# A change to a kernel

A Trainium2 kernel in raw Bass. Each change is traced through the code before it is run; then its result is given, and at the end why.

## The inputs

From the reference program:

~~~python
D_MODEL = 1024
BATCH = 1
SEQ = 512
DEPTH = 2
N_MIXERS = 2
EPS = 1e-6
ATTN_HEADS = 16
ATTN_KV_HEADS = 4
ATTN_HEAD_DIM = D_MODEL // ATTN_HEADS
ATTN_GROUP = ATTN_HEADS // ATTN_KV_HEADS
WINDOW = 128
BLOCK = 128
ROPE_THETA = 500000.0
ROPE_DIM = ATTN_HEAD_DIM // 4
Q_W = ATTN_HEADS * ATTN_HEAD_DIM
KV_W = ATTN_KV_HEADS * ATTN_HEAD_DIM
MEM_LEN = 256
MEM_HEADS = 4
MEM_HEAD_DIM = 128
MEM_W = MEM_HEADS * MEM_HEAD_DIM
LRU_WIDTH = D_MODEL
LRU_BLOCKS = 8
LRU_BLOCK_DIM = LRU_WIDTH // LRU_BLOCKS
LRU_C = 8.0
CONV_WIDTH = 4
CONV_LEFT = (CONV_WIDTH - 1) // 2
ATTN_IN_W = Q_W + 2 * KV_W + MEM_W
LRU_IN_W = 2 * LRU_WIDTH + MEM_W
MIX_OUT_W = Q_W + MEM_W
D_FF = 4 * D_MODEL
NEG = -1e30
GRID_W = 64
WIN_H_MAX = 8
WIN_W = 16
COL_BLOCK = 16
COL_SLAB = 32
NA_HEADS = 8
NA_HEAD_DIM = 64
NA_WIDTH = NA_HEADS * NA_HEAD_DIM
GLA_HEADS = 4
GLA_DK = 64
GLA_DV = 128
GLA_QK_WIDTH = GLA_HEADS * GLA_DK
GLA_V_WIDTH = GLA_HEADS * GLA_DV
GLA_GATE_RANK = 16
GLA_TAU = 16.0
def setup_inputs(seed=0):
    out = dict(first_inputs(seed))
    for name, value in second_inputs(seed + 1).items():
        if name != "x":
            out[name + "_2"] = value
    return out
def setup_inputs(seed=0):
    import zlib
    import numpy as np
    out = dict(_drawn_inputs(seed))
    spreads = {}
    factors = {'mem_norm': 7.019,
     'attn_sinks': 8.0,
     'lru_ba': 36.867,
     'lru_bx': 8.0,
     'ffn1_norm_2': 4.528,
     'na_rpb_2': 3.245,
     'na_gain_2': 16.299,
     'gla_gain_2': 27.004,
     'ffn2_norm_2': 6.389,
     'b_gate_f_2': 2.939,
     'b_gate_b_2': 2.746}
    for name, (base, spread) in spreads.items():
        noise = np.random.default_rng([zlib.crc32(name.encode()), seed]).standard_normal(out[name].shape)
        drawn = base * np.exp(spread * noise) if base else spread * noise
        out[name] = __import__('jax').numpy.asarray(drawn.astype(out[name].dtype))
    for name, factor in factors.items():
        out[name] = (out[name] * factor).astype(out[name].dtype)
    return out
~~~

## The kernel

This version passes the check below. Parts that the changes do not touch are left out, as marked.

~~~python
import itertools
import math
import numpy as np
import concourse.bass as bass
from concourse import mybir
F32 = mybir.dt.float32
F32R = mybir.dt.float32r
I32 = mybir.dt.int32
U8 = mybir.dt.uint8
ALU = mybir.AluOpType
ACT = mybir.ActivationFunctionType
AX_X = mybir.AxisListType.X
P = 128
D = 1024
DT = D // P
S = 512
SB = S // P
# ... lines 18 to 22 left out
WIN_HEADS, WIN_KV, WIN_GROUP, WIN_D = 16, 4, 4, 64
# ... lines 24 to 29 left out
NA_HEADS, NA_D = 8, 64
GLA_HEADS, GLA_DK, GLA_DV = 4, 64, 128
GLA_TAU = 16.0
NEG = -1e30
SLAB_T = 16
# ... lines 35 to 49 left out
    def __init__(self, name, kind, slabs, tiles, blocks, layer=None, group=None, norm=None, next_norm=None, src=None,
                 alpha=None, last=False, tile0=0):
        self.name, self.kind, self.slabs, self.tiles, self.blocks = name, kind, slabs, tiles, blocks
# ... lines 53 to 56 left out
        self.last = last
def plan():
    ph = []
    norm = 0
    for l in range(DEPTH):
        if l == 0:
            ph.append(Phase("in1_0", "proj", 8, 16, 2, norm=norm, layer=0))
            for m in range(DEPTH):
                ph.append(Phase(f"memk{m}", "memory", 2, 16, 2, layer=m))
                ph.append(Phase(f"memv{m}", "memory", 2, 16, 1, layer=m))
            ph.append(Phase("out1_0", "resid", 8, 12, 1, src="mix", alpha=1.0, last=True, next_norm=norm + 1, layer=0))
# ... lines 68 to 102 left out
NORMS = 12
MID = 4
def gained(n):
    return n - (n > MID)
BY_NAME = {_p.name: _p for _p in PHASES}
MEM_SLAB = BY_NAME["memk0"].at["slab"]
MEM_SLABS = 8
IN_TILES = (10, 8, 0, 2, 4, 6, 12, 14)
GATED_TILES = (12, 13, 14, 15, 8, 9, 10, 11, 16, 17, 18, 19, 0, 1, 4, 5, 20, 21, 22, 23, 2, 3, 6, 7)
NEAR_BLOCKS = ((16, 17), (18, 19)) + ((),) * 6
# ... lines 113 to 119 stand in the diff
PRODUCTS = [(None, None), (0, 0), (0, 1)] + [(s, None) for s in range(1, NSTEP)]
NPROD = len(PRODUCTS)
LAST_OF = [max(j for j, (t, _) in enumerate(PRODUCTS) if t == s) for s in range(NSTEP)]
GLINK = 2
SPREAD = (4, 5, 2, 3)
def level_bank(j, half):
    return 2 * ((2 * j + half + 2 * (j == NPROD - 1)) % 3)
def level_products(H, d):
    if H <= 64:
# ... lines 129 to 132 left out
def program(nc, a, out):
    def sem(name):
        return nc.alloc_semaphore(name)
    base = 16512
    KB = 1024
# ... lines 138 to 143 left out
    w_raw = at("w_raw", [2, SLAB_T * P], F32, o_raw)
    w_hi = at("w_hi", [2, SLAB_T * P], F32R, o_spl)
    w_lo = at("w_lo", [2, SLAB_T * P], F32R, o_spl + 16 * KB)
# ... lines 147 to 158 left out
    mixA_hi = at("mixA_hi", [12, S], F32R, o_big + 32 * KB)
    mixA_lo = at("mixA_lo", [12, S], F32R, o_big + 56 * KB)
# ... lines 161 to 174 left out
    vtok_w = at("vtok_w", [SB, WIN_KV * WIN_D], F32, o_big + 20 * KB)
# ... lines 176 to 195 left out
    nk = at("nk", [4, S], F32, o_big + 56 * KB)
# ... lines 197 to 215 left out
    ident = const("ident", [P])
# ... lines 217 to 225 left out
    tmp = const("tmp", [2, S])
# ... lines 227 to 232 left out
    esink = const("esink", [2, 4])
    rowsum = const("rowsum", [2, 4])
    den = const("den", [4])
    rec = const("rec", [4])
# ... lines 237 to 242 left out
    nsink = const("nsink", [WIN_HEADS])
# ... lines 244 to 248 left out
    gmid = esink[:].rearrange("p u (d f) -> p u d f", d=2)
# ... lines 250 to 252 left out
    mid_sq, mid_ss = tmp[:, 0, :], tmp[:, 1, :]
    ps = nc.alloc_psum_tensor("ps", [P, 8, BANK], F32)
# ... lines 255 to 292 left out
    hid_ready = sem("hid_ready")
    s_ready = sem("s_ready")
    s_read = sem("s_read")
    mx_done = sem("mx_done")
    nm_ready = sem("nm_ready")
    sm_ready = sem("sm_ready")
    exp_done = sem("exp_done")
    esink_done = sem("esink_done")
    pt_psum = sem("pt_psum")
# ... lines 302 to 307 stand in the diff
    ot_hi = sem("ot_hi")
    ot_ready = sem("ot_ready")
    rope_step = sem("rope_step")
    rope_sc = sem("rope_sc")
    rope_in = sem("rope_in")
    rope_t = sem("rope_t")
    rope_u = sem("rope_u")
    rope_done = sem("rope_done")
    vt_psum = sem("vt_psum")
# ... lines 317 to 401 left out
    def window_units():
        us = []
        for pair, half, b in itertools.product(range(2), range(2), range(SB)):
            u = Unit()
            kbs = [k for k in (b - 1, b, b + 1) if 0 <= k < SB]
            u.nk, u.d, u.kind, u.wide, u.nh, u.s_bank = len(kbs), WIN_D, "window", True, 4, 0
            k0 = kbs[0] * P
            heads = [(g, 2 * half + i) for g in range(2) for i in range(2)]
            u.q = [proj[g * WIN_D:(g + 1) * WIN_D, pair * 4 + i, b * P:(b + 1) * P] for g, i in heads]
            u.k = [proj[g * WIN_D:(g + 1) * WIN_D, 8 + pair, k0:k0 + u.nk * P] for g, i in heads]
# ... lines 412 to 424 stand in the diff
        us = []
        q0, nh = ((12, 4), (16, 2))[l]
        hi, lo, t0 = ((mixA_hi, mixA_lo, 8), (mixM_hi, mixM_lo, 0))[l]
        for b, h0 in itertools.product(range(SB), range(0, MEM_HEADS, nh)):
            u = Unit()
            u.nk, u.d, u.kind, u.layer, u.nh = MEM // P, MEM_D, "memory", l, nh
            u.q = [proj[:, q0 + h0 + i, b * P:(b + 1) * P] for i in range(nh)]
            u.k = [mk[l][:, h0 + i, :] for i in range(nh)]
            u.mask, u.scale = None, MEM_D ** -0.5
            u.v = [[mv[l][:, kb, (h0 + i) * MEM_D:(h0 + i + 1) * MEM_D] for i in range(nh)] for kb in range(2)]
            u.s_bank, u.pt_bank, u.o_bank, u.ot_bank = ((0, 4, 2, 3), (4, 5, 6, 6))[l]
            u.wide, u.o_col, u.ot_col = False, 0, 256 * l
            u.last, u.ntile = True, nh
            u.hi = [hi[:, t0 + h0:t0 + h0 + nh, b * P:(b + 1) * P]]
            u.lo = [lo[:, t0 + h0:t0 + h0 + nh, b * P:(b + 1) * P]]
            us.append(u)
        return us
    def near_units(l):
        us = []
        for half in range(2):
            for j in range(NCB):
                c0 = j * CB + NA_OFF[j]
                u = Unit()
                u.nk, u.d, u.kind, u.j, u.half, u.nh, u.s_bank = 2, NA_D, "near", j, half, 4, 0
                u.q, u.k = [], []
                for h in (half * 4 + i for i in NEAR_ORDER):
                    lo = NA_D * (h % 2)
                    u.q.append(nq[lo:lo + NA_D, h // 2, j * P:(j + 1) * P])
                    u.k.append(nk[lo:lo + NA_D, h // 2, :].rearrange("p (r c) -> p r c", c=COLS)
# ... lines 454 to 458 left out
                u.v = [[vtok_n[:, j, kb, (half * 4 + i) * NA_D:(half * 4 + i + 1) * NA_D] for i in NEAR_ORDER]
                       for kb in range(2)]
                u.pt_bank, u.o_bank, u.ot_bank = 2, 4, 5
                u.wide, u.o_col, u.ot_col = False, 0, 0
                u.last, u.ntile, u.nf = half == 1, 4, NCB * l + j
                u.hi = [mixN_hi[:, t, j * P:(j + 1) * P] for t in range(4)]
                u.lo = [mixN_lo[:, j, t, :] for t in range(4)]
                us.append(u)
        return us
    SECTIONS = {"window": window_units() + memory_units(0), "mem1": memory_units(1),
                "near0": near_units(0), "near1": near_units(1)}
    un = fin = 0
    for name, us in SECTIONS.items():
# ... lines 472 to 476 left out
    def score_sb(u):
        if u.n < 2:
            return sc_first[u.n][:]
        rows = sc_n if u.kind == "near" else sc_m if u.kind == "memory" and u.layer else sc
        return rows[:, u.n % 2, :, 0:u.nk * P]
    def turned(u):
        if u.kind == "memory" and u.layer:
            return pt_m[:, u.n % 2].rearrange("p b h k -> p b (h k)")
        return (pt_n if u.kind == "near" else pt)[:, u.n % 2, 0:u.nk, :]
    def turned_ps(u):
        if u.nh == 2:
            return ps[:, u.pt_bank, :].rearrange("p (b c) -> p b c", b=u.nk)
        return ps[:, u.pt_bank:u.pt_bank + u.nk, :]
    def score_ps(u):
        if u.wide:
            return ps[:, 0:4, :].rearrange("p (g b) k -> p g (b k)", g=2)[:, :, 0:2 * u.nk * P]\
                .rearrange("p g (h k) -> p g h k", h=2)
        return ps[:, u.s_bank:u.s_bank + u.nh // 2, :].rearrange("p b (h k) -> p (b h) k", h=2)
# ... lines 495 to 505 left out
        half = len(pieces) // 2
# ... lines 507 to 535 left out
    def _(sp):
# ... lines 537 to 543 left out
        sp.dma_start(ident[:], a["ident"]).then_inc(const_in, 16)
        sp.dma_start(na_mask[:], a["na_mask"]).then_inc(const_in, 16)
        for p in PHASES:
            w = p.tiles * P
            if p.name == "in1_1":
                sp.wait_ge(o_psum, SECTIONS["window"][-1].n + 1)
# ... lines 550 to 568 left out
    def _(pool):
# ... lines 570 to 573 left out
        for step, half in enumerate((4, 2, 1)):
# ... lines 575 to 577 left out
        def rope_halves(n):
# ... lines 579 to 583 left out
            t0 = ROPE_TILES[2 * n]
            for lane in (0, WIN_D):
                for to, src in ((lane, lane + 8), (lane + 8, lane)):
                    pool.dma_start(rope_r[to:to + 8, :, :], proj[src:src + 8, t0:t0 + 2, :]).then_inc(rope_in, 16)
# ... lines 588 to 593 left out
        def squares(n, wait, own=DT):
# ... lines 595 to 697 left out
        for p in PHASES:
            if p.name == "out1_1":
                n = gained(MIX_NEXT)
                squares(n, lambda m: pool.wait_ge(evac, 3 * m + half_out(0, 0)), 4)
                for b in range(4):
                    pool.wait_ge(half_sq, b + 1)
                    pool.wait_ge(ssq_ready, 4 + b + DT * n)
                    pool.tensor_tensor(ssq[:], ssq[:], tmp[:, b % 2, :], ALU.add).then_inc(ssq_ready, 1)
# ... lines 706 to 721 left out
    def _(pe):
# ... lines 723 to 789 left out
        def first_out(q, k0, k1):
            s = MEM_SLAB + MEM_SLABS + q
            if k0 == 0:
                pe.wait_ge(lo_done, s + 1)
                if q == 0:
                    pe.wait_ge(evac, EV0 + Q * s)
                    pe.wait_ge(ot_ready, SECTIONS["window"][15].f + 1)
# ... lines 797 to 819 left out
        def near_out(p):
            l, s0 = p.layer - 2, p.at["slab"] + 2
            by_row = dict(j=NCB, r=ROWS)
            pe.wait_ge(ot_ready, SECTIONS[f"near{l}"][-1].f + 1)
# ... lines 824 to 838 left out
        def memory_slab(n):
            s, l, part = MEM_SLAB + n, n // 4, n % 4
# ... lines 841 to 854 left out
            pe.wait_ge(lo_done, MEM_SLAB + 4 * l + 4)
# ... lines 856 to 866 left out
        def scores(u):
            if u.n:
                pe.wait_ge(s_read, u.n)
            if u.kind == "memory" and u.layer == 0:
                pe.wait_ge(evac, EV0 + Q * (MEM_SLAB + 4))
# ... lines 872 to 879 left out
        def turn_probs(u):
            pe.wait_ge(exp_done, u.n + 1)
            if u.kind == "window" and u.nk == 3:
                pe.wait_ge(evac, EV0 + Q * (MEM_SLAB + sum(m < u.n for m in MEM_UNITS)))
            if u.n:
                pe.wait_ge(pt_ready, u.n)
            for kb in range(u.nk):
                for i in range(u.nh):
                    last = pe.transpose(turned_ps(u)[:, kb, i * P:(i + 1) * P],
                                        score_sb(u)[:, i, kb * P:(kb + 1) * P], ident[:])
            last.then_inc(pt_psum, 1)
        def weigh(u):
            pe.wait_ge(pt_ready, u.n + 1)
            if u.n:
                pe.wait_ge(o_ready, u.n)
            for i in range(u.nh):
                for kb in range(u.nk):
# ... lines 897 to 902 stand in the diff
            else:
                pe.wait_ge(o_ready, u.n + 1)
            if u.f:
                pe.wait_ge(ot_ready, u.f)
            for t in range(u.ntile):
                last = pe.transpose(ps[:, u.ot_bank, u.ot_col + t * P:u.ot_col + (t + 1) * P],
                                    out_row(u)[:, t * P:(t + 1) * P], ident[:])
            last.then_inc(ot_psum, 1)
        def attention(us):
            for u in us[:2]:
                if us is not SECTIONS["window"]:
                    scores(u)
            for n, u in enumerate(us):
                turn_probs(u)
                if n + 2 < len(us):
# ... lines 918 to 928 stand in the diff
            turn_out(us[-1])
            first_out(1, 6, 8)
            pe.wait_ge(ot_ready, us[-1].f + 1)
        def half_slab(s, b, bank, ready=None):
            for k in range(DT):
                if ready is not None:
                    pe.wait_ge(xg_ready, ready + k + 1)
                t = (b * DT + k) * P
# ... lines 937 to 941 left out
        def gated(p):
            l, s0 = p.layer - 2, p.at["slab"]
            us = SECTIONS[f"near{l}"]
# ... lines 945 to 954 left out
            def levels(j):
# ... lines 956 to 961 left out
                for half in range(2):
# ... lines 963 to 969 left out
                    heads = [(slice(GLA_DK * n, GLA_DK * (n + 1)), ps[:, level_bank(j, half) + n, :]) for n in range(2)]
                    if j == 0:
                        for b in range(SB):
                            cols = slice(b * P, (b + 1) * P)
                            for rows, to in heads:
                                last = pe.matmul(to[:, cols], gqk[rows, 2 + half, cols], gqk[rows, half, cols],
                                                 start=True, stop=True)
                    else:
                        for c0, s0_, t0, w in level_products(STEPS[s], d):
                            for rows, to in heads:
                                last = pe.matmul(to[:, c0:c0 + w], dec[rows, s % 3, 1, half, s0_:s0_ + P],
                                                 dec[rows, s % 3, 0, half, t0:t0 + w], start=True, stop=True)
                    last.then_inc(a_psum, 1)
            def turn_gated():
                pe.wait_ge(evac, EV0 + Q * (s0 + 6))
                for half in range(2):
                    pe.wait_ge(a_read, places + 2 * (NPROD - 2) + half)
                    for b in range(2):
                        for h in range(4):
                            last = pe.transpose(ps[:, (4, 0)[half] + b, h * P:(h + 1) * P],
                                                gv[:, h, (2 * half + b) * P:(2 * half + b + 1) * P], ident[:])
# ... lines 991 to 1133 left out
        def mixer():
# ... lines 1135 to 1161 left out
            def out(h, part, b, k0=0, k1=4):
# ... lines 1163 to 1165 left out
                if h and b == 0 and part == 0:
                    pe.wait_ge(ot_ready, M1[-1].f + 1)
# ... lines 1168 to 1205 left out
            pe.wait_ge(ot_ready, M1[-1].f + 1)
# ... lines 1207 to 1252 left out
    def _(act):
        def split_high(s, q, w, i=0, stride=0):
            act.wait_ge(slab_in[q], 16 * (s // 2 + 1) + 8 * stride * i)
            if not (isinstance(i, int) and s < 2):
                act.wait_ge(mm_done, Q * (s - 1) + Q * stride * i)
            act.activation(w_hi[:, q, 0:w], w_raw[:, q, 0:w], ACT.Copy).then_inc(hi_done, 1)
        def pick(t, j):
            return t[:, bass.ds(j, 1), :].rearrange("p a s -> p (a s)")
        def each_slab(p, epilogue, first=0, after=None):
            s0, n2 = p.at["slab"], p.slabs // 2
            w = max(p.tiles, p.next_tiles) * P
            def body(i, split):
                for q in range(2):
                    ahead = p.name == "out1_0" and isinstance(i, int) and i == q == 0
                    if ahead:
                        act.wait_ge(slab_in[0], 16 * (s0 // 2 + 2))
                        act.wait_ge(mm_done, Q * (s0 + 1))
                        for n, done in enumerate((out_hi, hi_done)):
                            h = slice(6 * P * n, 6 * P * (n + 1))
                            act.activation(w_hi[:, 0, h], w_raw[:, 0, h], ACT.Copy).then_inc(done, 1)
# ... lines 1273 to 1288 left out
        def epilogue(p):
            s0 = p.at["slab"]
            def relu2(i, q):
                for b in range(2):
                    j = 4 * i + (2 * q + b)
                    act.wait_ge(hval, j + (p.at["hid"] + 1))
                    act.activation(pick(hid_hi, j), tmp[:, b, :], ACT.Copy).then_inc(hid_h, 1)
            def swiglu(i, q):
                j = 2 * i + q
                act.wait_ge(evac, 2 * Q * i + (EV0 + Q * (s0 + q) + 2))
                act.activation(tmp[:, 0, :], tmp[:, 0, :], ACT.Silu).then_inc(silu_done, 1)
                act.wait_ge(hval, j + (p.at["hid"] + 1))
                act.activation(pick(hid_hi, j), tmp[:, 1, :], ACT.Copy).then_inc(hid_h, 1)
            def resid(i, q):
                if not p.last or p.next_norm == NORMS - 1:
                    return
                for b in range(p.blocks):
# ... lines 1306 to 1309 left out
                    act.activation(pick(xg_hi, m), pick(x, m), ACT.Copy, scale=g).then_inc(xg_h, 1)
            def proj_done(i, q):
                if p.name == "in1_0" and 2 * i + q == p.slabs - 1:
                    exponentials(SECTIONS["window"][0], 0)
            return {"relu2": relu2, "swiglu": swiglu, "resid": resid,
                    "proj": proj_done if p.name == "in1_0" else lambda i, q: None}[p.kind]
        def rms(n):
            act.wait_ge(ss_mm, gained(n) + 1)
            act.activation(r_bc[:], ps[:, 7, :], ACT.Sqrt, bias=(eps2_c if n == MID + 1 else eps_c)[:],
                           scale=1.0 / D).then_inc(ss_rt, 1)
            if n == MID + 1:
                act.wait_ge(mid_mm, 1)
                act.activation(sq[:], ps[:, 6, :], ACT.Sqrt, bias=eps_c[:], scale=1.0 / D).then_inc(mid_rt, 1)
        def memory_high():
            for k in range(DT):
                act.wait_ge(mem_g, k + 1)
                act.activation(mem_hi[:, k, :], mem_raw[:, k, :], ACT.Copy).then_inc(mem_h, 1)
        def first_tables(slab):
# ... lines 1328 to 1330 left out
            if slab == 2:
                act.wait_ge(mem_ss, 1)
                act.activation(mem_rms, ps[:, 6, 0:MEM], ACT.Sqrt, bias=eps_c[:], scale=1.0 / D).then_inc(mem_rt, 1)
            if slab == 3:
                memory_high()
            if slab == 1:
                values([vtok_w[:, 2 * n:2 * n + 2, :].rearrange("p b d -> p (b d)") for n in range(2)],
                       NVT["window"])
# ... lines 1339 to 1341 left out
        def exponentials(u, n):
            s_ = score_sb(u)
            act.wait_ge(nm_ready, u.n + 1)
            if n >= 2:
                act.wait_ge(rec_done, u.n - 1)
            for i in range(u.nh):
                last = act.activation(s_[:, i, :], s_[:, i, :], ACT.Exp, bias=nmx[:, u.n % 2, i:i + 1],
                                      accum_out=rowsum[:, u.n % 2, i:i + 1])
            last.then_inc(exp_done, 1)
            if u.kind == "window":
                act.wait_ge(sm_ready, u.n + 1)
                act.activation(esink[:, u.n % 2, :], smx[:, u.n % 2, :], ACT.Exp).then_inc(esink_done, 1)
        def take_turned(u, n):
            act.wait_ge(pt_psum, u.n + 1)
            if n >= 2:
                act.wait_ge(o_psum, u.n - 1)
            act.activation(turned(u), turned_ps(u), ACT.Copy).then_inc(pt_ready, 1)
        def attention(us):
            if us is not SECTIONS["window"]:
                exponentials(us[0], 0)
            for n, u in enumerate(us):
                alone = u.kind == "window" and n not in MEM_UNITS
                if alone:
                    take_turned(u, n)
                if n + 1 < len(us):
# ... lines 1367 to 1372 stand in the diff
        def values(dsts, n0):
            for n, dst in enumerate(dsts):
                act.wait_ge(vt_psum, n0 + n + 1)
                act.activation(dst, ps[:, 4 + n % 2, :], ACT.Copy).then_inc(vt_ready, 1)
        def mixer():
            lam = lam_s
            def split(s):
                split_high(s, s % 2, SLAB_T * P)
            def first_tap(n):
# ... lines 1382 to 1425 left out
            def high(n):
                act.wait_ge(y_done, n + 1)
                act.activation(mixL_hi[:, n, :], l_y[:, n % 2, :], ACT.Copy).then_inc(y_hi, 1)
            def next_high(h, b):
                m = 4 * h + b
                act.wait_ge(evac, half_out(h, b))
                if h:
                    if b >= 2:
                        act.wait_ge(ssq_ready, DT * gained(MIX_NEXT) + 3 + b)
                    act.activation(tmp[:, b % 2, :], x[:, m, :], ACT.Square).then_inc(half_sq, 1)
                act.activation(xg_hi[:, m, :], x[:, m, :], ACT.Copy, scale=v("norm", DT * MIX_NEXT + m)).then_inc(xg_h, 1)
# ... lines 1437 to 1474 left out
        def gated(p):
# ... lines 1476 to 1514 left out
            def weighed(half):
# ... lines 1516 to 1518 left out
                act.activation(gfin[:, h, :], ps[:, h, :], ACT.Copy, scale=v("gla_gain", l)).then_inc(gy_raw, 1)
# ... lines 1520 to 1522 left out
            def turned_values(j):
                act.wait_ge(vt_psum, NVT[f"near{l}"] + j + 1)
                bank = (2, 4)[j % 2]
                act.activation(vtok_n[:, j], ps[:, bank:bank + 2, :], ACT.Copy).then_inc(vt_ready, 1)
            def square(u):
                act.wait_ge(o_ready, u.n + 1)
# ... lines 1529 to 1533 left out
            act.activation(gqk[:, 0:2, :], gqk[:, 0:2, :], ACT.Copy, scale=GLA_DK ** -0.5).then_inc(gprep, 1)
# ... lines 1535 to 1563 left out
            for n, u in enumerate(us):
# ... lines 1565 to 1569 left out
                if n == 1:
                    act.wait_ge(g_out, 2 * (l + 1))
                    act.activation(mixG_hi[:], gfin[:], ACT.Copy).then_inc(gy_hi, 1)
# ... lines 1573 to 1580 left out
        def near_out(p):
            l = p.layer - 2
            for m in range(DT):
                act.wait_ge(evac, EV0 + Q * (p.at["slab"] + 2) + m + 1)
                act.activation(xg_hi[:, m, :], x[:, m, :], ACT.Copy, scale=v("norm", DT * p.next_norm + m)).then_inc(xg_h, 1)
# ... lines 1586 to 1589 left out
        for q in range(2):
            act.wait_ge(x_in[q], 16)
            for m in range(4 * q, 4 * q + 4):
                act.activation(xg_hi[:, m, :], x[:, m, :], ACT.Copy, scale=v("norm", m)).then_inc(xg_h, 1)
            if q == 0:
                act.wait_ge(slab_in[0], 16)
                for n, done in enumerate((first_hi, hi_done)):
                    h = slice(DT * P * n, DT * P * (n + 1))
                    act.activation(w_hi[:, 0, h], w_raw[:, 0, h], ACT.Copy).then_inc(done, 1)
# ... lines 1599 to 1602 left out
        for n, p in enumerate(PHASES):
# ... lines 1604 to 1625 left out
            if p.kind == "swiglu" and p.group == 0 and p.name in ("up2_0_0_0", "up2_1_0_0"):
                act.wait_ge(cw_in, 16 * (int(p.name[4]) + 1))
                act.activation(codew_hi[:], codew_raw[:], ACT.Copy).then_inc(cw_hi_done, 1)
        act.wait_ge(evac, EV0 + Q * TOTAL["slab"])
        act.wait_ge(hid_ready, TOTAL["hid"])
        act.activation(tmp[:, 0, :], x[:, DT - 1, :], ACT.Square).then_inc(end_sq, 1)
        act.wait_ge(ss_mm, gained(NORMS - 1) + 1)
        act.activation(den[:].unsqueeze(2), ps[:, 4:8, 0:1], ACT.Sqrt, bias=eps_c[:], scale=1.0 / D).then_inc(end_rt, 1)
    @blk.vector
    def _(dve):
        def pick(t, j):
            return t[:, bass.ds(j, 1), :].rearrange("p a s -> p (a s)")
        def split_low(s, q, w, i=0, stride=0):
            dve.wait_ge(hi_done, (s + 1) + stride * i)
            dve.tensor_tensor(w_lo[:, q, 0:w], w_raw[:, q, 0:w], w_hi[:, q, 0:w].bitcast(F32), ALU.subtract)\
                .then_inc(lo_done, 1)
# ... lines 1642 to 1661 left out
        def epilogue(p):
# ... lines 1663 to 1681 left out
            def relu2(i, q):
                buffers_free(i, q)
                for b in range(2):
                    block_done(i, q, b)
                    dve.tensor_tensor(tmp[:, b, :], ps[:, 2 * q + b, :], r_bc[:], ALU.mult).then_inc(evac, Q // 2)
# ... lines 1687 to 1695 left out
            def swiglu(i, q):
                j = 2 * i + q
                buffers_free(i, q)
                for b in range(2):
                    block_done(i, q, b)
                    dve.tensor_tensor(tmp[:, b, :], ps[:, 2 * q + b, :], r_bc[:], ALU.mult).then_inc(evac, Q // 2)
                read(i, q, 1)
                dve.wait_ge(silu_done, j + (p.at["swi"] + 1))
                dve.tensor_tensor(tmp[:, 1, :], tmp[:, 0, :], tmp[:, 1, :], ALU.mult).then_inc(hval, 1)
# ... lines 1705 to 1707 left out
            def resid(i, q):
# ... lines 1709 to 1716 left out
                if p.name == "out1_0" and isinstance(i, int) and i == q == 0:
# ... lines 1718 to 1721 left out
                    dve.tensor_tensor(w_lo[:, 0, 6 * P:12 * P], w_raw[:, 0, 6 * P:12 * P],
                                      w_hi[:, 0, 6 * P:12 * P].bitcast(F32), ALU.subtract).then_inc(lo_done, 1)
# ... lines 1724 to 1734 left out
        def rms(n):
            dve.wait_ge(ss_rt, gained(n) + 1)
            dve.reciprocal(r_bc[:], r_bc[:]).then_inc(r_ready, 1)
            dve.wait_ge(r_ready, gained(n) + 1)
        def middle_norm(slab):
            if slab == 1:
                dve.wait_ge(mid_rt, 1)
                dve.reciprocal(sq[:], sq[:]).then_inc(mid_r, 1)
# ... lines 1743 to 1747 left out
        def memory_gains():
            dve.wait_ge(mem_rt, 1)
            dve.reciprocal(mem_rms, mem_rms).then_inc(mem_r, 1)
# ... lines 1751 to 1754 left out
        def memory_low():
            for k in range(DT):
                dve.wait_ge(mem_h, k + 1)
                dve.tensor_tensor(mem_lo[:, k, :], mem_raw[:, k, :], mem_hi[:, k, :].bitcast(F32), ALU.subtract)\
# ... lines 1759 to 1770 left out
        def memory_slab(n):
            s, l, part = MEM_SLAB + n, n // 4, n % 4
# ... lines 1773 to 1781 left out
        def front(u, n):
# ... lines 1783 to 1792 left out
            elif u.mask is not None:
# ... lines 1794 to 1799 left out
            dve.tensor_reduce(mx[:, 0:u.nh], s_, AX_X, ALU.max).then_inc(mx_done, 1)
            dve.wait_ge(mx_done, u.n + 1)
            if n >= 2:
                dve.wait_ge(exp_done, u.n - 1)
                if u.kind == "window":
                    dve.wait_ge(esink_done, u.n - 1)
            if u.kind == "window":
                sinks = nsink[:, u.sink:u.sink + 4]
                dve.scalar_tensor_tensor(out=nmx[:, u.n % 2, :], in0=mx[:], scalar=-1.0, in1=sinks, op0=ALU.mult,
                                         op1=ALU.min).then_inc(nm_ready, 1)
                dve.wait_ge(nm_ready, u.n + 1)
                dve.tensor_tensor(smx[:, u.n % 2, :], nmx[:, u.n % 2, :], sinks, ALU.subtract)\
# ... lines 1812 to 1827 stand in the diff
                              ps[:, u.o_bank, u.o_col:u.o_col + u.nh * u.d].rearrange("p (h d) -> p h d", h=u.nh),
                              rec[:, 0:u.nh].unsqueeze(2).to_broadcast([P, u.nh, u.d]), ALU.mult).then_inc(o_ready, 1)
        def near_var(u):
            dve.wait_ge(nss_done, u.nf + 1)
            dve.tensor_scalar(nvar[:], nss[:], 1.0 / (NA_HEADS * NA_D), EPS, ALU.mult, ALU.add).then_inc(nvar_done, 1)
        def near_scale(u):
            dve.wait_ge(npow_done, u.nf + 1)
            dve.wait_ge(o_ready, u.n + 1)
            dve.tensor_scalar(out_row(u), out_row(u), npow[:], None, ALU.mult).then_inc(on_ready, 1)
        def finish(u, between=None):
            dve.wait_ge(ot_psum, u.f + 1)
            src = ps[:, u.ot_bank, u.ot_col:u.ot_col + u.ntile * P]
            if u.kind == "near":
                parts = [(src[:, t * P:(t + 1) * P], u.hi[t], u.lo[t],
                          v("na_gain", 4 * (u.nf // NCB) + t)) for t in range(4)]
                for s_, hi, lo, g in parts:
                    last = dve.tensor_scalar(hi, s_, g, None, ALU.mult)
                last.then_inc(ot_hi, 1)
                if between is not None:
                    between()
                dve.wait_ge(ot_hi, u.f + 1)
                for s_, hi, lo, g in parts:
                    last = dve.scalar_tensor_tensor(out=lo, in0=s_, scalar=g, in1=hi.bitcast(F32), op0=ALU.mult,
                                                    op1=ALU.subtract)
                last.then_inc(ot_ready, 1)
            else:
                s_ = src.rearrange("p (t q) -> p t q", t=u.ntile)
                dve.tensor_copy(u.hi[0], s_).then_inc(ot_hi, 1)
                dve.wait_ge(ot_hi, u.f + 1)
                dve.tensor_tensor(u.lo[0], s_, u.hi[0].bitcast(F32), ALU.subtract).then_inc(ot_ready, 1)
        def attention(us):
            for n, u in enumerate(us[:2]):
# ... lines 1860 to 1872 stand in the diff
            finish(us[-1])
        rope_n = [0]
        def rope_link(ins):
            rope_n[0] += 1
            ins.then_inc(rope_step, 1)
            dve.wait_ge(rope_step, rope_n[0])
        def rope_angles():
            dve.wait_ge(win_in, 32)
            rope_link(dve.tensor_copy(rope_ang[:], rope_pos[:]))
# ... lines 1882 to 1900 left out
        def rope(n):
# ... lines 1902 to 1905 left out
            dve.tensor_tensor(tmp[:, n % 2, :], rope_r[:, n % 2, :], rope_sin[:], ALU.mult).then_inc(rope_t, 1)
# ... lines 1907 to 1909 left out
            dve.tensor_tensor(tile, tile, tmp[:, n % 2, :], ALU.add).then_inc(rope_done, 1)
        def lam_tables():
# ... lines 1912 to 1920 left out
            link(dve.reciprocal(z, z))
# ... lines 1922 to 1932 left out
        def mixer():
# ... lines 1934 to 1938 left out
            def split(s):
                split_low(s, s % 2, SLAB_T * P)
# ... lines 1941 to 2093 left out
        def gated(p):
# ... lines 2095 to 2121 left out
            def place(j):
                s, d = PRODUCTS[j]
                for half in range(2):
                    dve.wait_ge(a_psum, places + 2 * j + half + 1)
                    bank, heads = level_bank(j, half), slice(2 * half, 2 * half + 2)
# ... lines 2127 to 2146 left out
            def inverse():
                dve.wait_ge(grt_done, l + 1)
                dve.reciprocal(ginv[:], ginv[:]).then_inc(gr_done, 1)
# ... lines 2150 to 2164 left out
            def gate_low():
                dve.wait_ge(gy_hi, l + 1)
                dve.tensor_tensor(mixG_lo[:], gfin[:], mixG_hi[:].bitcast(F32), ALU.subtract).then_inc(gy_ready, 1)
# ... lines 2168 to 2266 left out
        both = v("norm", DT * (MID + 1), DT)
        dve.tensor_tensor(both, both, v("norm", DT * MID, DT), ALU.mult).then_inc(gain_ready, 1)
        dve.tensor_scalar(nsink[:], v("sinks", 0, WIN_HEADS), -1.0, None, ALU.mult).then_inc(hb_done, 1)
# ... lines 2270 to 2290 left out
        for half, add, done in ((4, 1, 1), (2, 1, 2), (1, DT - 2, 0)):
# ... lines 2292 to 2329 left out
        dve.reciprocal(rec[:], den[:]).then_inc(end_r, 1)
# ... lines 2331 to 2337 left out
def slabs_of(w, order, per_slab, ktiles):
    k, m = w.shape
    t = w.reshape(ktiles, P, m // P, P).transpose(2, 1, 0, 3)[order]
    n = len(order) // per_slab
    t = t.reshape(n, per_slab, P, ktiles * P).transpose(0, 2, 1, 3)
    return np.ascontiguousarray(t.reshape(n, P, per_slab * ktiles * P))
def layout(i):
    f = {k: np.asarray(val) for k, val in i.items()}
    a = {}
    a["x"] = np.ascontiguousarray(f["x"][0].T.reshape(DT, P, S).transpose(1, 0, 2))
    a["mem"] = np.ascontiguousarray(f["mem"][0].T.reshape(DT, P, MEM).transpose(1, 0, 2))
# ... lines 2349 to 2357 left out
    put("norm", np.concatenate([feature_tiles(n) for n in norms + [f["final_norm_2"]]], axis=1))
    put("conv_w", f["lru_conv_w"][0].reshape(CONV, DT, P).transpose(2, 1, 0).reshape(P, DT * CONV))
# ... lines 2360 to 2363 left out
    put("b_gate", np.concatenate([feature_tiles(f[n][l]) for l in range(DEPTH) for n in ("b_gate_f_2", "b_gate_b_2")],
# ... lines 2365 to 2369 left out
    sinks = f["attn_sinks"][0].reshape(2, 2, 2, 2).transpose(0, 2, 1, 3).ravel()
    put("sinks", np.broadcast_to(sinks, (P, WIN_HEADS)))
    freq = np.float32(500000.0) ** (np.float32(-2.0) * np.arange(8, dtype=np.float32) / np.float32(16))
    lane = np.arange(P) % WIN_D
    put("inv_freq", np.where(lane < 8, -freq[lane % 8], np.where(lane < 16, freq[lane % 8], 0)).astype(np.float32)[:, None])
    a["vecs"] = cols
    a["ident"] = np.eye(P, dtype=np.float32)
# ... lines 2377 to 2398 left out
    cw = np.zeros((DEPTH, D, P), np.float32)
    cw[..., 0:16], cw[..., 32:48] = f["w_in_2"][..., 3072:3088], f["w_in_2"][..., 3088:3104]
    a["codew"] = np.ascontiguousarray(cw.reshape(DEPTH, DT, P, P).transpose(0, 2, 1, 3))
    for l in range(DEPTH):
        kv = f["w_mem_kv"][l]
        a[f"memk{l}"] = slabs_of(kv[:, :512], range(4), 2, DT)
        a[f"memv{l}"] = np.ascontiguousarray(kv[:, 512:].reshape(2, 4, P, 512).transpose(0, 2, 1, 3).reshape(2, P, 2048))
    w = f["attn_w_in"][0]
    heads = [h for i_ in range(4) for h in (i_, 4 + i_)] + [h for i_ in range(4) for h in (8 + i_, 12 + i_)]
    wq = w[:, :1024].reshape(D, WIN_HEADS, WIN_D)[:, heads].reshape(D, 1024)
    a["in1_0"] = slabs_of(np.concatenate([wq, w[:, 1024:]], axis=1),
                          [t for t0 in IN_TILES for t in (t0, t0 + 1)], 2, DT)
    tiles = [t for t0 in (0, 2, 8, 4, 10, 6, 12, 14, 16, 18) for t in (t0, t0 + 1)]
    a["in1_1"] = slabs_of(f["lru_w_in"][0], tiles, 2, DT)
    g = np.stack([f["lru_wa"][0, 0], f["lru_wx"][0, 0], f["lru_wa"][0, 1], f["lru_wx"][0, 1]], axis=1)
# ... lines 2414 to 2420 stand in the diff
        for h in range(2):
            a[f"up1_{l}_{h}"] = slabs_of(f["w_up"][l], range(16 * h, 16 * h + 16), 2, DT)
            a[f"down1_{l}_{h}"] = slabs_of(f["w_down"][l][2048 * h:2048 * (h + 1)], range(8), 1, 16)
        for n in range(2):
            wg_, wu, wd = (f[f"ffn{n + 1}_{x}_2"][l] for x in ("wg", "wu", "wd"))
            both = np.concatenate([wg_, wu], axis=1)
            j0 = 0
            for h, nj in enumerate((12, 10)):
                order = [o for j in range(j0, j0 + nj) for o in (j, 22 + j)]
                a[f"up2_{l}_{n}_{h}"] = slabs_of(both, order, 2, DT)
                a[f"down2_{l}_{n}_{h}"] = slabs_of(wd[j0 * P:(j0 + nj) * P], range(8), 1, nj)
                j0 += nj
        w2 = np.ascontiguousarray(f["w_in_2"][l][:, :3072])
        a[f"in2_{l}"] = slabs_of(w2, list(GATED_TILES), 2, DT)
        rows = [f["w_out_2"][l][512:], f["w_out_2"][l][near_feat]]
        a[f"out2_{l}"] = np.concatenate([slabs_of(r, range(4 * h, 4 * h + 4), 4, 4) for r in rows for h in range(2)])
    return a
def kernel(**inputs):
# ... lines 2439 to 2448 left out
    return np.ascontiguousarray(r.results[0]["out_dram"].reshape(D, S).T)[None]
~~~

## The check

Each version is built for the chip and then run in the instruction-level simulator with its race detector on. The run must end, and the outputs must be finite and agree with the reference within bounds. A version can fail by a data race, a semaphore race, a deadlock, NaN or inf, wrong values, a read of memory that it has not written, or a refusal by the build. The simulator fills memory that was never written with NaN and refuses most reads of bytes that still belong to an earlier tile.

## Change 1, to the kernel above

~~~diff
--- before.py
+++ after.py
@@ -113,7 +113,8 @@
 NEAR_OUT = ((), (), (0,), (1,), (2,), (3,), (4,), (5,))
 ROPE_TILES = (8, 9, 0, 1, 2, 3, 4, 5, 6, 7)
 MEM_UNITS = (0, 3, 7, 8, 11, 12, 15, 16)
-MEM_SPLITS = {1: 2, 6: 3, 9: 4, 10: 5, 12: 6, 13: 7, 16: 8, 17: 9}
+MEM_SPLITS = {0: 2, 3: 3, 8: 4, 11: 6, 12: 7, 16: 8, 17: 9}
+MEM_AHEAD = {11: 5}
 OUT_FILL = {17: (0, 0, 4), 18: (0, 4, 8), 19: (1, 0, 4)}
 STEPS = [256, 128] + LEVELS
 NSTEP = len(STEPS)
@@ -302,6 +303,7 @@
     pt_ready = sem("pt_ready")
     o_psum = sem("o_psum")
     den_done = sem("den_done")
+    rec_read = sem("rec_read")
     rec_done = sem("rec_done")
     o_ready = sem("o_ready")
     ot_psum = sem("ot_psum")
@@ -412,13 +414,13 @@
             u.mask = win_mask[:, (kbs[0] - b + 1) * P:(kbs[0] - b + 1 + u.nk) * P]\
                 .unsqueeze(1).to_broadcast([P, 2, u.nk * P])
             u.scale = WIN_D ** -0.5
-            u.v = [[vtok_w[:, kb, (2 * pair + g) * WIN_D:(2 * pair + g + 1) * WIN_D] for g, i in heads] for kb in kbs]
+            u.v = [[vtok_w[:, kb, (2 * pair + g) * WIN_D:(2 * pair + g + 1) * WIN_D] for g in range(2)] for kb in kbs]
             u.sink = (2 * pair + half) * 4
             u.pt_bank, u.o_bank, u.o_col, u.ot_bank, u.ot_col = 4, 7, 0, 7, 256
             u.last, u.ntile = True, 2
-            t0 = 4 * pair + half
-            u.hi = [mixA_hi[:, t0:t0 + 3:2, b * P:(b + 1) * P]]
-            u.lo = [mixA_lo[:, t0:t0 + 3:2, b * P:(b + 1) * P]]
+            t0 = 4 * pair + 2 * half
+            u.hi = mixA_hi[:, t0:t0 + 2, b * P:(b + 1) * P]
+            u.lo = mixA_lo[:, t0:t0 + 2, b * P:(b + 1) * P]
             us.append(u)
         return us
     def memory_units(l):
@@ -897,6 +899,22 @@
                     last = pe.matmul(ps[:, u.o_bank, u.o_col + i * u.d:u.o_col + (i + 1) * u.d],
                                      turned(u)[:, kb, i * P:(i + 1) * P], u.v[kb][i], start=(kb == 0), stop=(kb == u.nk - 1))
             last.then_inc(o_psum, 1)
+        def weigh_window(u):
+            pe.wait_ge(rec_done, u.n + 1)
+            if u.n:
+                pe.wait_ge(o_ready, u.n)
+            for i in range(2):
+                for g in range(2):
+                    h = 2 * g + i
+                    last = pe.matmul(ps[g * WIN_D:(g + 1) * WIN_D, u.ot_bank, u.ot_col + i * P:u.ot_col + (i + 1) * P],
+                                     rec[:, h:h + 1].to_broadcast([P, WIN_D]), ident[:], start=True, stop=True)
+            last.then_inc(ot_psum, 1)
+            pe.wait_ge(pt_ready, u.n + 1)
+            for kb in range(u.nk):
+                for g in range(2):
+                    last = pe.matmul(ps[g * WIN_D:(g + 1) * WIN_D, u.o_bank, u.o_col:u.o_col + 2 * P], u.v[kb][g],
+                                     turned(u)[:, kb, 2 * g * P:2 * (g + 1) * P], start=(kb == 0), stop=(kb == u.nk - 1))
+            last.then_inc(o_psum, 1)
         def turn_out(u):
             if u.kind == "near":
                 pe.wait_ge(on_ready, u.nf + 1)
@@ -918,11 +936,14 @@
                     scores(us[n + 2])
                 if n in OUT_FILL and n + 2 >= len(us):
                     first_out(*OUT_FILL[n])
-                if n and us[n - 1].last:
+                if n and us[n - 1].kind == "memory":
                     turn_out(us[n - 1])
                 if n in MEM_UNITS:
                     memory_slab(MEM_UNITS.index(n))
-                weigh(u)
+                if u.kind == "window":
+                    weigh_window(u)
+                else:
+                    weigh(u)
                 if n in OUT_FILL and n + 2 < len(us):
                     first_out(*OUT_FILL[n])
             first_out(1, 4, 6)
@@ -1367,6 +1388,15 @@
                     exponentials(us[n + 1], n + 1)
                 if not alone:
                     take_turned(u, n)
+                if us is SECTIONS["window"] and n in MEM_AHEAD:
+                    split = MEM_SLAB + MEM_AHEAD[n]
+                    split_high(split, split % 2, SLAB_T * P)
+                if u.kind == "window":
+                    act.wait_ge(o_psum, u.n + 1)
+                    if n:
+                        act.wait_ge(o_ready, u.n)
+                    act.activation(tmp[:, 1, 0:2 * P], ps[:, u.ot_bank, u.ot_col:u.ot_col + 2 * P], ACT.Copy)\
+                        .then_inc(rec_read, 1)
                 if us is SECTIONS["window"] and n in MEM_SPLITS:
                     split = MEM_SLAB + MEM_SPLITS[n]
                     split_high(split, split % 2, SLAB_T * P)
@@ -1812,16 +1842,25 @@
                     .then_inc(sm_ready, 1)
             else:
                 dve.tensor_scalar(nmx[:, u.n % 2, 0:u.nh], mx[:, 0:u.nh], -1.0, None, ALU.mult).then_inc(nm_ready, 1)
+        def inverse_window(u):
+            dve.wait_ge(exp_done, u.n + 1)
+            dve.wait_ge(esink_done, u.n + 1)
+            dve.tensor_tensor(den[:], rowsum[:, u.n % 2, :], esink[:, u.n % 2, :], ALU.add).then_inc(den_done, 1)
+            dve.wait_ge(den_done, u.n + 1)
+            dve.reciprocal(rec[:], den[:]).then_inc(rec_done, 1)
+        def finish_window(u):
+            dve.wait_ge(rec_read, u.n + 1)
+            dve.wait_ge(o_psum, u.n + 1)
+            o = tmp[:, 0, 0:2 * P]
+            dve.tensor_tensor(o, ps[:, u.o_bank, u.o_col:u.o_col + 2 * P], tmp[:, 1, 0:2 * P], ALU.mult).then_inc(o_ready, 1)
+            dve.wait_ge(o_ready, u.n + 1)
+            o = o.rearrange("p (t q) -> p t q", t=2)
+            dve.tensor_copy(u.hi, o).then_inc(ot_hi, 1)
+            dve.wait_ge(ot_hi, u.f + 1)
+            dve.tensor_tensor(u.lo, o, u.hi.bitcast(F32), ALU.subtract).then_inc(ot_ready, 1)
         def back(u):
             dve.wait_ge(exp_done, u.n + 1)
-            if u.kind == "window":
-                dve.wait_ge(esink_done, u.n + 1)
-                dve.tensor_tensor(den[:], rowsum[:, u.n % 2, :], esink[:, u.n % 2, :], ALU.add)\
-                    .then_inc(den_done, 1)
-                dve.wait_ge(den_done, u.n + 1)
-                dve.reciprocal(rec[:], den[:]).then_inc(rec_done, 1)
-            else:
-                dve.reciprocal(rec[:, 0:u.nh], rowsum[:, u.n % 2, 0:u.nh]).then_inc(rec_done, 1)
+            dve.reciprocal(rec[:, 0:u.nh], rowsum[:, u.n % 2, 0:u.nh]).then_inc(rec_done, 1)
             dve.wait_ge(rec_done, u.n + 1)
             dve.wait_ge(o_psum, u.n + 1)
             dve.tensor_tensor(out_sb(u).rearrange("p (h d) -> p h d", h=u.nh),
@@ -1860,13 +1899,21 @@
                 if us is not SECTIONS["window"]:
                     front(u, n)
             for n, u in enumerate(us):
+                if u.kind == "window":
+                    inverse_window(u)
                 if n + 2 < len(us):
                     front(us[n + 2], n + 2)
+                if us is SECTIONS["window"] and n in MEM_AHEAD:
+                    split = MEM_SLAB + MEM_AHEAD[n]
+                    split_low(split, split % 2, SLAB_T * P)
                 if us is SECTIONS["window"] and n in MEM_UNITS:
                     memory_slab(MEM_UNITS.index(n))
-                back(u)
-                if n and us[n - 1].last:
-                    finish(us[n - 1])
+                if u.kind == "window":
+                    finish_window(u)
+                else:
+                    back(u)
+                    if n and us[n - 1].kind != "window" and us[n - 1].last:
+                        finish(us[n - 1])
                 if us is SECTIONS["window"] and n in MEM_SPLITS:
                     split = MEM_SLAB + MEM_SPLITS[n]
                     split_low(split, split % 2, SLAB_T * P)
@@ -2414,7 +2461,9 @@
     a["gates"] = np.ascontiguousarray(g.reshape(DT, 4, P, P).transpose(2, 0, 1, 3).reshape(P, DT, 4 * P))
     for l in range(DEPTH):
         if l == 0:
-            a["out1_0"] = slabs_of(f["w_out"][0], range(8), 1, 12)
+            wo = f["w_out"][0]
+            pairs = wo[:1024].reshape(WIN_HEADS, WIN_D, D)[heads].reshape(1024, D)
+            a["out1_0"] = slabs_of(np.concatenate([pairs, wo[1024:]]), range(8), 1, 12)
         else:
             rows = [f["w_out"][1][512 * k:512 * (k + 1)] for k in range(3)]
             a["out1_1"] = np.concatenate([slabs_of(r, range(4 * h, 4 * h + 4), 4, 4) for h in range(2) for r in rows])
~~~

### Trace

1. Hunks in order.
   - `MEM_SPLITS` is rekeyed, and `MEM_AHEAD = {11: 5}` is new.
   - Semaphore `rec_read` is new.
   - Window units: `u.v[kb]` now has two entries (g), `t0 = 4 * pair + 2 * half`, and `u.hi`/`u.lo` become plain APs of two adjacent mixA tiles.
   - PE `weigh_window`: writes bank 7 columns 256:512 (broadcast `rec`) and 0:256 (transposed output); increments `ot_psum` and `o_psum`.
   - PE `attention`: `turn_out` runs for memory units only.
   - ACT: early split 5, and a copy of bank 7 columns 256:512 into `tmp[:, 1, 0:256]`.
   - DVE: `inverse_window`, `finish_window` (uses `tmp[:, 0]`), and `back` without its window branch.
   - DVE `attention`: new order of calls.
   - Layout: rows of `out1_0` are permuted.

2. Head order. Can tiles and weight rows disagree? Window heads are `(g, 2*half+i)`, so position h = 2g+i. Q comes from tile `pair*4 + 2*half + i`, partitions 64g on. The layout puts heads `(i_, 4 + i_)` in tile i_, and `(8 + i_, 12 + i_)` in tile 4+i_. The new output has rows 64g..64g+63 and column block i, stored to tile `4*pair + 2*half + i`. That is the same tile and the same lanes. `wo[:1024].reshape(WIN_HEADS, WIN_D, D)[heads]` uses that same list, and no printed line rebinds `heads` in between. For pair 1, half 1, i=1, the tile is 7, heads 11 and 15, and `heads[14:16]` is (11, 15). Closed.

3. Matmul algebra. The rec product has stationary `rec[:, h:h+1].to_broadcast([P, WIN_D])` [128, 64] and moving `ident` [128, 128]. Its result [m, q] is rec[q, h] on 64 rows, which is the reciprocal for head 2g+i in column block i. The value product has stationary `u.v[kb][g]` [128, 64] (head 2·pair+g) and moving `turned(u)[:, kb, 2g*P : 2(g+1)*P]` [128, 256], giving [64, 256]. Columns agree with h=2g, 2g+1. Both fit half a bank. Outputs start at partitions 0 and 64, legal column tiles. A zero step in the free dimension of a stationary operand is an ordinary element step; the Trainium skill does not forbid it, and its fast-weight-load step range does not concern fp32.

4. Do the start flags destroy a partial sum? The Trainium skill's PSUM page says a first matmul clears bits, not data, over the bank in the quadrants written. The four rec matmuls are single, so only data matters, and it stays. Then for nk=3 the order is kb0 g0 (start, quadrants 0-1), kb0 g1 (start, quadrants 2-3), kb1 g0, kb1 g1, kb2. The g1 start touches only quadrants 2-3, and that page calls groups in different quadrants independent. Closed.

5. Bank 7 between engines. Unit n: ACT waits `o_psum >= n+1`, which follows every PE write of that unit, since matmuls complete in program order. DVE's multiply waits `rec_read >= n+1`, so ACT has finished. PE's unit n+1 waits `o_ready >= n+1`, the multiply's increment. Unit 0 has no such wait, but it waits `rec_done >= 1`, after DVE's earlier work; the rms read of bank 7 ended before r_bc was made. Unit 16 uses banks 2 and 3 for its outputs. No collision.

6. `tmp`. ACT writes `tmp[:, 1]` at unit n after `o_ready >= n`, the increment of the multiply that read it for n-1. DVE writes and reads `tmp[:, 0]` with `o_ready` and `ot_hi` waits on the read-after-writes, and the next unit's `den_done` wait comes before its multiply overwrites it. Rope uses `tmp[:, n % 2]` earlier on DVE; ACT's first write follows `rec_done` 1 through PE, so it is later. Whether left-out lines of `front` or `memory_slab` touch `tmp` cannot be read.

7. `rec`, `den`, `rowsum`. `rec` is single. `inverse_window(n+1)` follows `finish_window(n)`, which waited `o_psum >= n+1`, hence past PE's rec reads. `exponentials` for n+2 waits `rec_done >= n+1`, and that reciprocal follows the sum that read `rowsum` and `esink` of that parity. At unit 16 `back` overwrites `rec` after unit 15's `o_psum`. Closed.

8. Counters. Each window unit adds one each to `rec_done`, `o_psum`, `o_ready`, `ot_psum`, `ot_hi`, `ot_ready`: 16 after unit 15. At n=17 PE `turn_out(us[16])` waits `o_ready >= 17` and `ot_ready >= 16`, and raises `ot_psum` to 17; DVE `finish` waits 17. At n=16 the previous unit is a window and both engines skip it. `first_out` wants `ot_ready >= 16`, met at unit 15. `u.hi[0]` is now used only where `u.hi` is still a list. Closed.

9. Slab splits. Memory slab k runs on PE at `MEM_UNITS[k]` = 0, 3, 7, 8, 11, 12, 15, 16, before the unit's weigh. Split s overwrites slab s-2's slot.
   - Split 2 (unit 0) comes after `o_psum` 1, so slab 0 is done; split 3 at unit 3 likewise follows slab 1.
   - Split 4 at unit 8 comes after `o_psum` 9, so slabs 2 and 3 are both done, even if the value slabs are shared by both parts.
   - Split 5 at unit 11 follows `take_turned(11)`, after slab 3 at unit 8. Split 6 follows slab 4 through `o_psum` 12, and split 7 follows slab 5 at unit 12.
   - Splits 8 and 9 keep their units.
   - The consumers: slab 2 at unit 7 has splits 2 and 3; slab 4 at 11 has split 4; slab 5 at 12 has split 5; slab 6 at 15 has splits 6 and 7, which also covers `MEM_SLAB + 4 * l + 4`.
   - Order stays 2 to 9, so `hi_done` and `lo_done` counts hold.

10. Deadlock at units 0, 11, 15? Unit 11:
    - PE does `turn_probs(11)`, `scores(13)`, slab 4, weigh.
    - DVE does inverse 11, front 13, low 5, memory 4, finish.
    - ACT does exponentials 12, take 11, high 5, then waits `o_psum` 12.
    - Front 13 needs scores 13; high 5 needs earlier slabs; slab 4 needs split 4.
    - PE's weigh needs `rec_done` 12 and `pt_ready` 12, both given before any wait on it.

    At unit 0, ACT runs exponentials 1 and take 0 before the `o_psum` wait, and DVE's inverse 0 precedes its memory evacuation. At unit 15, exponentials 16 precede the wait too. No cycle.

11. Operands and space. The DVE multiply has one PSUM input (`ps`) and one SBUF input. The ACT copy is fp32 PSUM to SBUF. Both `o` and `u.hi` are [128, 2, 128]. No buffer is added.

12. mixA timing. Unit 0 now writes tiles 0 and 1 in its own iteration, where it earlier wrote 0 and 2 one iteration later. Whether another tensor overlays tile 1 until later is in left-out lines.

13. Weighing. No fault follows from the printed lines. The riskiest new access is ACT's write of `tmp[:, 1]`, closed by `act.wait_ge(o_ready, u.n)`; the residue is hidden overlays and the zero-step stationary operand. The forecast is a pass.

Verdict before the run: it passes the check (chance of passing: 82 in 100).

### Result

The version passed the check.

## Why change 1 passed

A near version failed with a data race:

~~~text
PsumBankConflict: PSUM bank conflict (core 0): Activation READ(ps) and the earlier PE WRITE(ps) both use PSUM bank 7, partitions 0-31, and nothing orders them: the earlier instruction is PE instruction #473 and engine Activation is only synchronized with PE instructions through #470.
Prior Instruction I-2209 :  PE Matmult out=[dt.float32@ps_set+3584:[[4096, 64], [1, 256]]] in=[dt.float32@pt_87_set+512:[[3072, 128], [1, 256]], dt.float32@vtok_w_85_set+256:[[1024, 128], [1, 64]]] start_tensor_calc=False stop_tensor_calc=True tile_size=(128, 64) tile_position=(0, 0) 
[cut]
~~~

From that version to this one:

~~~diff
--- before.py
+++ after.py
@@ -113,6 +113,7 @@
 NEAR_OUT = ((), (), (0,), (1,), (2,), (3,), (4,), (5,))
 ROPE_TILES = (8, 9, 0, 1, 2, 3, 4, 5, 6, 7)
-MEM_UNITS = (0, 3, 4, 7, 8, 11, 12, 15)
-MEM_SPLITS = {0: 2, 3: 3, 4: 4, 7: 5, 8: 6, 11: 7, 12: 8, 15: 9}
+MEM_UNITS = (0, 3, 7, 8, 11, 12, 15, 16)
+MEM_SPLITS = {0: 2, 3: 3, 8: 4, 11: 6, 12: 7, 16: 8, 17: 9}
+MEM_AHEAD = {11: 5}
 OUT_FILL = {17: (0, 0, 4), 18: (0, 4, 8), 19: (1, 0, 4)}
 STEPS = [256, 128] + LEVELS
@@ -1388,6 +1389,9 @@
                 if not alone:
                     take_turned(u, n)
+                if us is SECTIONS["window"] and n in MEM_AHEAD:
+                    split = MEM_SLAB + MEM_AHEAD[n]
+                    split_high(split, split % 2, SLAB_T * P)
                 if u.kind == "window":
-                    act.wait_ge(ot_psum, u.f + 1)
+                    act.wait_ge(o_psum, u.n + 1)
                     if n:
                         act.wait_ge(o_ready, u.n)
@@ -1900,4 +1904,7 @@
                 if n + 2 < len(us):
                     front(us[n + 2], n + 2)
+                if us is SECTIONS["window"] and n in MEM_AHEAD:
+                    split = MEM_SLAB + MEM_AHEAD[n]
+                    split_low(split, split % 2, SLAB_T * P)
                 if us is SECTIONS["window"] and n in MEM_UNITS:
                     memory_slab(MEM_UNITS.index(n))
~~~

The exposed place is bank 7. `weigh_window` writes columns 256:512 with the `rec` products, increments `ot_psum`, then writes columns 0:256 with the value products and increments `o_psum`. ACT reads columns 256:512. The columns are disjoint, but the bank and quadrants are shared. The Trainium skill's PSUM page says a TensorE write colliding with a ScalarE read raises `PSUM_COLLISION` even at disjoint columns; the message enforces the same rule.

`act.wait_ge(o_psum, u.n + 1)` holds ACT until the value products end, matmuls completing in program order. `act.wait_ge(o_ready, u.n)`, `rec_read` and PE's own `o_ready` wait order the rest.

The near version waited on `ot_psum` there. Its message shows PE #473, `start_tensor_calc=False stop_tensor_calc=True`, into `ps_set+3584` (7 × 512, column 0 of bank 7), with ACT synchronized only through #470. The operand offsets give kb=1, g=0 of a two-block unit. Counting back over three value products, #470 is the last `rec` product, the one carrying `ot_psum`. Unit 0 is likely; unit 4 would show the same offsets.

The trace in hindsight. The forecast was right. Step 5 decided it: "ACT waits `o_psum >= n+1`, which follows every PE write of that unit" is exactly what the near version lacked. The recount agrees: 16 window units, splits 2 to 9 in order, slab 4 at unit 11, heads 11 and 15 in tile 7. Step 13 ranked the `tmp[:, 1]` write above this bank order, which was the closer risk. Step 12 rested on left-out overlays, and step 6 on left-out uses of `tmp` and the place of rope; the pass settles these for the simulator. The zero-step stationary operand of step 3 was accepted by this build and simulation; a chip run is not run.

To carry over. When TensorE writes two products into one PSUM bank without waiting for the reader in between, and separate semaphores signal them, check that another engine's read of the first waits for the last of these matmuls into that bank's quadrants, even if its columns are finished.
